# Transformer block: layer norms, windowed attention with sink, gated pooling, MLP

A Trainium2 kernel in Tile, and a series of changes to it. Each change is traced through the code, then its result is given.

`startup` normalises the embeddings, builds K and V with TensorE and stores the scaled embeddings to `RD`, while a `Background` list interleaves layer-norm and split work with the matmuls. `phase1` runs 48 attention steps and spends units of the q, u and g projection stream between their parts through `fill`. `phase2` does pooling, gating, the output projection and the MLP in two groups of six row tiles. Each fp32 product in `three` is three matmuls over high and low halves, and the k, v, q, u, g and attention results leave PSUM through ScalarE or VectorE into `stage` tiles whose stores to DRAM are deferred and then issued on `nc.sync`. Tile derives the semaphores from the accesses to each tile, and slot counts per tag bound how far the engines run ahead.

## The inputs

The reference program's inputs, by name, type and shape:

~~~text
x_prompt: float32 [1, 1024, 1024]
x_sample: float32 [1, 512, 1024]
meta_tokens: float32 [16, 1024]
ln_emb_g: float32 [1024]
ln_emb_b: float32 [1024]
w_in: float32 [1, 1024, 4096]
sink: float32 [1, 16]
w_pool: float32 [1, 4, 128, 128]
pool_scale: float32 [1, 512]
w_bo_attn: float32 [1, 1024, 1024]
w_bo_pool: float32 [1, 512, 1024]
w_out: float32 [1, 1024, 1024]
ln1_g: float32 [1, 1024]
ln1_b: float32 [1, 1024]
w_mlp1: float32 [1, 1024, 4096]
b_mlp1: float32 [1, 4096]
w_mlp2: float32 [1, 4096, 1024]
b_mlp2: float32 [1, 1024]
ln2_g: float32 [1, 1024]
ln2_b: float32 [1, 1024]
~~~

## The kernel

This version passes the check below. Parts that the changes do not touch are left out, as marked.

~~~python
import numpy as np
import concourse.bass as bass
import concourse.tile as tile
from concourse import mybir
F32 = mybir.dt.float32
F32R = mybir.dt.float32r
AF = mybir.ActivationFunctionType
ALU = mybir.AluOpType
PSUM = bass.MemoryType.PSUM
DRAM = bass.MemoryType.DRAM
P = 128
D = 1024
KD = D // P
NMETA = 16
SP_, SS = 1024, 512
NTOK = SP_ + SS
NALL = NMETA + NTOK
NT = NTOK // P
M0 = NTOK
HD = 64
NKV = 4
GQ = 4
WIN = 128
DFF = 4096
ALPHA = float(2.0 ** 0.25)
EPS = 1e-5
NEG = -1.0e30
STAGE = 7
GT = 6
GN = GT * P
CH = GN // 2
SLOPES = [float(np.float32(2.0 ** (-8.0 * (h + 1) / 16))) for h in range(16)]
C_G0, C_B0, C_G1, C_B1, C_BM1, C_PS = 0, 8, 16, 24, 32, 64
NCOL = 68
def f32(ap):
    return ap.bitcast(F32)
class Background:
    def __init__(self):
        self.items = []
    def add(self, gen, every=1, delay=0):
        it = [gen, every, -delay]
        self.items.append(it)
        return it
    def tick(self):
        for it in list(self.items):
            it[2] += 1
            if it[2] >= it[1]:
                it[2] = 0
                if next(it[0], None) is None:
                    if it in self.items:
                        self.items.remove(it)
    def finish(self, it):
        if it in self.items:
            self.items.remove(it)
            for _ in it[0]:
                pass
def run_all(gen):
    for _ in gen:
        pass
class Trunk:
    def __init__(self, tc, a, y_p, y_s):
        self.tc, self.nc, self.a = tc, tc.nc, a
        self.y_p, self.y_s = y_p, y_s
        self.bg = Background()
        self.flip = 0
        self.clock = 0
        self.stage_n = 0
        self.deferred = []
    def pool(self, name, bufs=1, side="left", space=None):
        kw = dict(name=name, bufs=bufs, reuse_waits="tile")
        if space is not None:
            kw["space"] = space
        if space is None:
            kw["side"] = side
        return self.tc.alloc_tile_pool(**kw)
    def mm(self, out, st, mv, start, stop):
        self.nc.tensor.matmul(out, st, mv, start=start, stop=stop)
    def three(self, out, sh, sl, mh, ml, first, last, share_st=True):
        self.mm(out, sh, mh, first, False)
        self.mm(out, sh, ml, False, False)
        self.mm(out, sl, mh, False, last)
        self.clock += 1
        while self.deferred and self.deferred[0][0] <= self.clock:
            self._emit_store()
    def _emit_store(self):
        _, _, _, dst, src = self.deferred.pop(0)
        self.nc.sync.dma_start(dst, src)
    def store(self, kind, dst, src, delay=4):
        self.deferred.append((self.clock + delay, kind, self.stage_n, dst, src))
    def flush(self, kind):
        while any(d[1] == kind for d in self.deferred):
            self._emit_store()
    def hi(self, out, in_):
        self.nc.scalar.copy(out, in_)
    def lo(self, out, x, hi):
        self.nc.vector.tensor_tensor(out, x, f32(hi), op=ALU.subtract)
    def stage(self, shape, name):
        while self.deferred and self.stage_n - self.deferred[0][2] >= STAGE - 3:
            self._emit_store()
        self.stage_n += 1
        return self.p_stage.tile(shape, F32, tag="stage", name=name)
    def evac_copy(self, dst, ps):
        self.flip ^= 1
        if self.flip:
            self.nc.scalar.copy(dst, ps)
        else:
            self.nc.vector.tensor_copy(dst, ps)
    def raw(self, key, src, shape=(P, D)):
        t = self.p_raw.tile([P, D], F32, tag="raw", name=f"raw_{key}")
        v = t if tuple(shape) == (P, D) else t[:, : shape[1]]
        self.nc.sync.dma_start(v, src)
        return t
    def split(self, raw, hl, parts=2, n=D, dst0=0):
        step = n // parts
        for i in range(parts):
            s = slice(i * step, (i + 1) * step)
            d = slice(dst0 + i * step, dst0 + (i + 1) * step)
            self.hi(hl[:, 0, d], raw[:, s])
            self.lo(hl[:, 1, d], raw[:, s], hl[:, 0, d])
            yield 1
    def new_hl(self, key):
        return self.p_hl.tile([P, 2, D], F32R, tag="hl", name=f"hl_{key}")
    def ln_stats(self, x, np_, mv, rs):
        nc = self.nc
        st = self.p_small.tile([P, 2, 6], F32, tag="st", name="st")
        for i in range(2):
            nc.vector.bn_stats(st[:np_, i, :], x[:np_, i * 512:(i + 1) * 512])
        nc.vector.bn_aggr(mv[:np_], st[:np_])
        nc.vector.tensor_scalar(rs[:np_], mv[:np_, 1:2], EPS, None, op0=ALU.add)
        nc.gpsimd.tensor_tensor(rs[:np_], rs[:np_], self.nhalf[:np_], op=ALU.pow)
    def ln_norm(self, out, x, np_, mv, rs, eng="act"):
        if eng == "dve":
            self.nc.vector.tensor_scalar(out[:np_], x[:np_], mv[:np_, 0:1], rs[:np_, 0:1],
                                         op0=ALU.subtract, op1=ALU.mult)
            return
        nm = self.p_small.tile([P, 1], F32, tag="nmr", name="nmr")
        self.nc.vector.scalar_tensor_tensor(nm[:np_], mv[:np_, 0:1], -1.0, rs[:np_, 0:1], op0=ALU.mult, op1=ALU.mult)
        self.nc.scalar.activation(out[:np_], x[:np_], AF.Identity, bias=nm[:np_, 0:1], scale=rs[:np_, 0:1])
    def ln_tiles(self, tiles, cg, cb, dst, tag="t", before=None, eng="act"):
        nc = self.nc
        ms = []
        def norm(i):
            x, r = tiles[i]
            self.ln_norm(x, x, r, *ms[i], eng=eng)
        for i, (x, r) in enumerate(tiles):
            mv = self.p_small.tile([P, 2], F32, tag="mv", name="mv")
            rs = self.p_small.tile([P, 1], F32, tag="rs", name="rs")
# ... lines 148 to 157 left out
        for k in range(KD):
            pt = self.ps.tile([P, 512], F32, tag=tag, name="pt")
# ... lines 160 to 170 left out
    def setup(self):
# ... lines 172 to 179 left out
        self.QT = pd.tile([D, NTOK], F32, name="QT")
        self.KT = pd.tile([NKV * HD, NALL], F32, name="KT")
        self.VD = pd.tile([NALL, NKV * HD], F32, name="VD")
        self.UT = pd.tile([512, NALL], F32, name="UT")
        self.GD = pd.tile([2 * D, NTOK], F32, name="GD")
        self.OT = pd.tile([D, NTOK], F32, name="OT")
        self.RD = pd.tile([NTOK, D], F32, name="RD")
        self.p_h = self.pool("hT")
        self.hT = [self.p_h.tile([P, 2, NALL], F32R, name=f"hT{k}") for k in range(KD)]
    def load_consts(self):
        nc, a, c = self.nc, self.a, self.p_c
        self.cols = c.tile([P, NCOL], F32, name="cols")
        nc.sync.dma_start(self.cols, a["cols"])
        self.ident = c.tile([P, P], F32, name="ident")
        nc.sync.dma_start(self.ident, a["ident"])
        self.nhalf = c.tile([P, 1], F32, name="nhalf")
        nc.gpsimd.memset(self.nhalf, -0.5)
    def load_consts2(self):
        nc, a, c = self.nc, self.a, self.p_c
        self.mask = c.tile([64, GQ], F32, name="mask")
        nc.sync.dma_start(self.mask, a["mask"])
        self.qscale = c.tile([P, KD], F32, name="qscale")
        nc.sync.dma_start(self.qscale, a["qscale"])
        self.invc = c.tile([P, 4, 8], F32, name="invc")
        nc.sync.dma_start(self.invc, a["invc"])
        self.sink = c.tile([P, 16], F32, name="sink")
        nc.sync.dma_start(self.sink, a["sink"].partition_broadcast(P))
        self.nsink = c.tile([P, 16], F32, name="nsink")
        self.wg = c.tile([P, 4, P], F32, name="wg")
        nc.sync.dma_start(self.wg, a["w_pool"])
    def startup(self):
        nc, a = self.nc, self.a
# ... lines 212 to 215 left out
        def load_x(t):
            x = p0.tile([P, D], F32, tag="x", bufs=6, name=f"x{t}")
            src = a["x_prompt"][t * P:(t + 1) * P] if t < 8 else a["x_sample"][(t - 8) * P:(t - 7) * P]
            nc.sync.dma_start(x, src)
            x0[t] = x
        load_x(0)
        load_x(1)
        load_x(2)
        self.load_consts()
        raws = [self.raw("k0", self.win[8]), self.raw("k1", self.win[9])]
        for t in (3, 4, 5):
            load_x(t)
        raws.append(self.raw("va", self.wv[0]))
        rvb = p0.tile([P, D], F32, name="raw_vb")
        nc.sync.dma_start(rvb, self.wv[1])
        raws.append(rvb)
        ag = p0.tile([P, D], F32, name="ag0")
        ab = p0.tile([P, D], F32, name="ab0")
        nc.sync.dma_start(ag, a["ln_emb_g"].partition_broadcast(P))
        nc.sync.dma_start(ab, a["ln_emb_b"].partition_broadcast(P))
        xm = p0.tile([NMETA, D], F32, name="xm")
        hls = [self.new_hl("k0"), self.new_hl("k1"),
               p0.tile([P, 2, D], F32R, name="hl_va"), p0.tile([P, 2, D], F32R, name="hl_vb")]
        def ln_group(c):
            tiles = [(x0[3 * c + i], P) for i in range(3)]
            if c == 3:
                tiles.append((xm, NMETA))
            col0 = 384 * c
            width = sum(r for _, r in tiles)
            def dst(k):
                s = slice(col0, col0 + width)
                return self.hT[k][:, 0, s], self.hT[k][:, 1, s]
            it = self.ln_tiles(tiles, C_G0, C_B0, dst, eng="dve" if c == 0 else "act")
            for n, _ in enumerate(it):
                if n >= len(tiles) and pend:
                    residual(pend.pop(0))
                yield 1
            pend.extend(3 * c + i for i in range(3))
        pend = []
        def residual(t):
            self.flush("r")
            r = p0.tile([P, D], F32, tag="r0", bufs=2, name=f"r0_{t}")
            nc.gpsimd.tensor_tensor(r, x0[t], ag, op=ALU.mult)
            nc.gpsimd.tensor_tensor(r, r, ab, op=ALU.add)
            self.store("r", self.RD[t * P:(t + 1) * P], r, delay=40)
            if t + 6 < NT:
                load_x(t + 6)
        def gemm(c):
            c0, n = 384 * c, 384 if c < 3 else 400
            for m in range(2):
                ps = self.ps.tile([P, 512], F32, tag="g", name="psk")
                for k in range(KD):
                    w = hls[m]
                    s = slice(c0, c0 + n)
                    self.three(ps[:, :n], w[:, 0, k * P:(k + 1) * P], w[:, 1, k * P:(k + 1) * P],
                               self.hT[k][:, 0, s], self.hT[k][:, 1, s], k == 0, k == KD - 1)
                    yield 1
                e = self.stage([P, 512], "ek")
                nc.scalar.copy(e[:, :n], ps[:, :n])
                self.store("k", self.KT[m * P:(m + 1) * P, c0:c0 + n], e[:, :n])
            rows = [((3 * c + i) * P, P) for i in range(3)]
            if c == 3:
                rows = rows + [(M0, NMETA)]
            for r0, r in rows:
                ps = self.ps.tile([P, 512], F32, tag="g", name="psv")
                for k in range(KD):
                    w = hls[2 + k // 4]
                    ws = slice((k % 4) * 256, (k % 4 + 1) * 256)
                    s = slice(r0, r0 + r)
                    self.three(ps[:r, :256], self.hT[k][:, 0, s], self.hT[k][:, 1, s],
                               w[:, 0, ws], w[:, 1, ws], k == 0, k == KD - 1)
                    yield 1
                e = self.stage([P, 512], "ev")
                nc.scalar.copy(e[:r, :256], ps[:r, :256])
                self.store("v", self.VD[r0:r0 + r], e[:r, :256])
        g0 = ln_group(0)
        for _ in range(6):
            next(g0)
        run_all(self.split(raws[0], hls[0]))
        run_all(g0)
        nc.gpsimd.tensor_scalar(ag, ag, ALPHA, 1.0, op0=ALU.mult, op1=ALU.mult)
        nc.gpsimd.tensor_scalar(ab, ab, ALPHA, 1.0, op0=ALU.mult, op1=ALU.mult)
        nc.sync.dma_start(xm, a["meta_tokens"])
        self.load_consts2()
        def splits():
            for i in range(1, 4):
                yield from self.split(raws[i], hls[i])
        self.bg.add(splits(), every=1)
        for c in range(4):
            lg = None
            if c < 3:
                lg = self.bg.add(ln_group(c + 1), every=2)
            for _ in gemm(c):
                self.bg.tick()
            if lg:
                self.bg.finish(lg)
        nc.vector.tensor_scalar(self.nsink, self.sink, -1.0, None, op0=ALU.mult)
        while pend:
            residual(pend.pop(0))
        self.p0 = p0
    def fm_chunks(self, w, chunks, evac, w0=0, nk=KD, half=None):
        for ci, (c0, n) in enumerate(chunks):
            ps = self.ps.tile([P, 512], F32, tag="g", name="psf")
            s = slice(c0, c0 + n)
            for k in range(nk):
                self.three(ps[:, :n], w[:, 0, k * P:(k + 1) * P], w[:, 1, k * P:(k + 1) * P],
                           self.hT[k][:, 0, s], self.hT[k][:, 1, s], k == 0, k == nk - 1)
                if k == nk - 1:
                    evac(ci, c0, n, ps)
                yield 1
    def phase1_units(self):
        nc = self.nc
        c3 = [(512 * i, 512) for i in range(3)]
        c4 = [(384 * i, 384) for i in range(3)] + [(1152, 400)]
        units = []
        def ev_q(m):
            def ev(ci, c0, n, ps):
                e = self.stage([P, 512], "eq")
                nc.scalar.activation(e, ps, AF.Copy, scale=self.qscale[:, m:m + 1])
                self.store("q", self.QT[m * P:(m + 1) * P, c0:c0 + n], e)
            return ev
        def ev_u(m):
            def ev(ci, c0, n, ps):
                e = self.stage([P, 512], "eu")
                self.evac_copy(e[:, :n], ps[:, :n])
                self.store("u", self.UT[m * P:(m + 1) * P, c0:c0 + n], e[:, :n])
            return ev
        def ev_g(m):
            def ev(ci, c0, n, ps):
                e = self.stage([P, 512], "eg")
                self.evac_copy(e, ps)
                self.store("g", self.GD[m * P:(m + 1) * P, c0:c0 + n], e)
            return ev
        for m in range(8):
            units.append((f"q{m}", self.win[m], c3, ev_q(m)))
        for m in range(4):
            units.append((f"u{m}", self.win[12 + m], c4, ev_u(m)))
        for m in range(16):
            units.append((f"g{m}", self.win[16 + m], c3, ev_g(m)))
        return units
    def phase1_stream(self, units, raws, hl0):
        hl = hl0
        for i, (key, src, chunks, ev) in enumerate(units):
            for j in range(i + 1, min(i + 4, len(units))):
                if j not in raws and j <= i + 3:
                    raws[j] = self.raw(units[j][0], units[j][1])
            nxt = sp = None
# ... lines 363 to 368 left out
                        sp = self.split(raws[i + 1], nxt)
                        next(sp)
                    elif n == 9:
                        next(sp)
                yield 1
            hl = nxt
    def attn_pools(self):
        self.p_a = self.pool("attn", side="right")
        self.base = self.p_a.tile([P, 2, 400], F32, name="base")
        self.nc.sync.dma_start(self.base, self.a["base"])
    def attn_kv_load(self, j, s):
        nc, pa = self.nc, self.p_a
        self.flush("k")
        self.flush("v")
        nb = 8 if s == 0 else 4
        t0 = 0 if s == 0 else SP_
        npair = nb // 2
        kr = pa.tile([P, 4 * 272], F32, tag="kraw", name="kraw")
        ks = self.KT[j * HD:(j + 1) * HD]
        for hf in range(2):
            v = kr[hf * 64:(hf + 1) * 64, :npair * 272].rearrange("p (i c) -> p i c", c=272)
            src = ks[:, t0:t0 + nb * P].rearrange("p (i e c) -> p i e c", e=2, c=P)
            nc.sync.dma_start(v[:, :, 0:P], src[:, :, 0])
            nc.sync.dma_start(v[:, :, P + NMETA:272], src[:, :, 1])
            nc.sync.dma_start(v[:, :, P:P + NMETA],
                              ks[:, M0:M0 + NMETA].unsqueeze(1).to_broadcast([HD, npair, NMETA]))
        vr = self.stage([P, 512], "vraw")
        nc.sync.dma_start(vr[:, :nb * HD].rearrange("p (b d) -> p b d", d=HD),
                          self.VD[t0:t0 + nb * P, j * HD:(j + 1) * HD].rearrange("(b p) d -> p b d", p=P))
        vm = pa.tile([P, HD], F32, tag="vmraw", name="vmraw")
        for r in range(8):
            nc.sync.dma_start(vm[r * NMETA:(r + 1) * NMETA, :], self.VD[M0:M0 + NMETA, j * HD:(j + 1) * HD])
        return kr, vr, vm, nb, npair
    def attn_kv_split(self, raw):
        nc, pa = self.nc, self.p_a
        kr, vr, vm, nb, npair = raw
        n = npair * 272
        kst = pa.tile([P, 4 * 272], F32R, tag="kst", bufs=2, name="kst")
        vv = pa.tile([P, 8, P], F32R, tag="vv", bufs=2, name="vv")
        vmm = pa.tile([P, P], F32R, tag="vmm", bufs=2, name="vmm")
        self.hi(kst[:, :n], kr[:, :n])
        nc.vector.tensor_tensor(kst[64:128, :n], kr[64:128, :n], f32(kst[64:128, :n]), op=ALU.subtract)
        r = vr[:, :nb * HD].rearrange("p (b d) -> p b d", d=HD)
        self.hi(vv[:, :nb, 0:HD], r)
        self.lo(vv[:, :nb, HD:P], r, vv[:, :nb, 0:HD])
        self.hi(vmm[:, 0:HD], vm)
        self.lo(vmm[:, HD:P], vm, vmm[:, 0:HD])
        return kst, vv, vmm
    class Step:
        pass
    def attn_steps(self):
        steps = []
        for j in range(NKV):
            for s in range(2):
                nb = 8 if s == 0 else 4
                for b in range(nb):
                    st = Trunk.Step()
                    st.j, st.s, st.b, st.nb = j, s, b, nb
                    st.tok = (0 if s == 0 else SP_) + b * P
# ... lines 428 to 444 left out
    def a_load_q(self, st):
        nc = self.nc
        self.flush("q")
        q = self.stage([P, 512], "qraw")
        src = self.QT[st.j * 256:(st.j + 1) * 256, st.tok:st.tok + P].rearrange("(h d) t -> d h t", d=HD)
        for hf in range(2):
            nc.sync.dma_start(q[hf * 64:(hf + 1) * 64].rearrange("p (h t) -> p h t", t=P), src)
        st.qraw = q
    def a_split_q(self, st):
        st.q = self.p_a.tile([P, 2, 512], F32R, tag="q", bufs=2, name="qhl")
        self.hi(st.q[:, 0], st.qraw)
        self.lo(st.q[:, 1], st.qraw, st.q[:, 0])
    def a_S(self, st, h):
        nc = self.nc
        if h == 0:
            st.S = self.p_a.tile([P, GQ, 400], F32, tag="S", bufs=2, name="S")
            st.mx = self.p_small.tile([P, GQ], F32, tag="mx", bufs=2, name="mx")
        ps = self.ps.tile([P, 512], F32, tag="s", name="pss")
        mv = st.kst[:, st.k0:st.k0 + st.n]
        for i in range(2):
            self.mm(ps[:, :st.n], st.q[:, i, h * P:(h + 1) * P], mv, i == 0, i == 1)
        nc.vector.tensor_tensor_reduce(st.S[:, h, :st.n], ps[:, :st.n], self.base[:, st.var, st.o0:st.o0 + st.n],
                                       SLOPES[4 * st.j + h], -3.0e38, op0=ALU.add, op1=ALU.max,
                                       accum_out=st.mx[:, h:h + 1])
    def a_softmax(self, st):
        nc = self.nc
        js = slice(4 * st.j, 4 * st.j + 4)
        nm = self.p_small.tile([P, GQ], F32, tag="nm", bufs=2, name="nm")
        den = self.p_small.tile([P, GQ], F32, tag="den", bufs=2, name="den")
        es = self.p_small.tile([P, GQ], F32, tag="es", bufs=2, name="es")
        rr = self.p_small.tile([P, GQ], F32, tag="rr", bufs=2, name="rr")
        nc.vector.scalar_tensor_tensor(nm, st.mx, -1.0, self.nsink[:, js], op0=ALU.mult, op1=ALU.min)
        nc.vector.tensor_tensor(es, self.sink[:, js], nm, op=ALU.add)
        nc.scalar.activation(es, es, AF.Exp)
        for h in range(GQ):
            nc.scalar.activation(st.S[:, h, :st.n], st.S[:, h, :st.n], AF.Exp, bias=nm[:, h:h + 1],
                                 accum_out=den[:, h:h + 1])
        st.den, st.es, st.rr = den, es, rr
    def a_softmax2(self, st):
        nc = self.nc
        den, es, rr = st.den, st.es, st.rr
        nc.vector.tensor_tensor(den, den, es, op=ALU.add)
        nc.vector.reciprocal(rr, den)
        st.pm = self.p_small.tile([P, GQ * NMETA], F32, tag="pm", bufs=2, name="pm")
        nc.vector.tensor_tensor(st.pm.rearrange("p (h m) -> p h m", m=NMETA),
                                st.S[:, :, st.meta:st.meta + NMETA],
                                rr.unsqueeze(2).to_broadcast([P, GQ, NMETA]), op=ALU.mult)
        for h in range(GQ):
            nc.gpsimd.tensor_scalar(st.S[:, h, :st.n], st.S[:, h, :st.n], rr[:, h:h + 1], 1.0,
                                    op0=ALU.mult, op1=ALU.mult)
        st.pt = {}
    def a_T(self, st, c):
        nc = self.nc
        if c >= len(st.blk):
            return
        blk, o = st.blk[c]
        ps = self.ps.tile([P, 512], F32, tag="t", name="ptt")
        for h in range(GQ):
            nc.tensor.transpose(ps[:, h * P:(h + 1) * P], st.S[:, h, o:o + P], self.ident)
        pt = self.p_a.tile([P, 2, 512], F32R, tag=f"pt{c}", name=f"pt{c}")
        self.hi(pt[:, 0], ps)
        self.lo(pt[:, 1], ps, pt[:, 0])
        st.pt[c] = pt
    def a_Tm(self, st):
        nc = self.nc
        ps = self.ps.tile([P, 512], F32, tag="t", name="ptm")
        nc.tensor.transpose(ps[:64, :P], st.pm, self.ident)
        d = self.stage([P, 512], "dm")
        nc.vector.tensor_tensor(d[:64].rearrange("p (h t) -> p h t", t=P),
                                ps[:64, :P].unsqueeze(1).to_broadcast([64, GQ, P]),
                                self.mask.unsqueeze(2).to_broadcast([64, GQ, P]), op=ALU.mult)
        mt = self.p_a.tile([P, 512], F32R, tag="mt", name="mt")
        self.hi(mt[:64], d[:64])
        nc.vector.tensor_tensor(mt[64:128], d[:64], f32(mt[:64]), op=ALU.subtract)
        st.mt = mt
    def a_PV(self, st):
        nc = self.nc
        ps = self.ps.tile([P, 512], F32, tag="o", name="pso")
        n = len(st.blk)
        for c in range(n):
            blk = st.blk[c][0]
            for i in range(2):
                self.mm(ps, st.vv[:, blk, :], st.pt[c][:, i], c == 0 and i == 0, False)
        self.mm(ps, st.vmm, st.mt, False, True)
        tmp = self.stage([64, 512], "otmp")
        nc.scalar.copy(tmp, ps[64:128])
        o = self.stage([64, 512], "o")
        nc.vector.tensor_tensor(o, ps[:64], tmp, op=ALU.add)
        self.store(
            "o", self.OT[st.j * 256:(st.j + 1) * 256, st.tok:st.tok + P].rearrange("(h d) t -> d h t", d=HD),
            o.rearrange("p (h t) -> p h t", t=P))
    def phase1(self):
# ... lines 537 to 540 left out
        def alloc(shape, dt, tag, name):
            return orig(shape, dt, tag=tag, name=name, bufs=bufs[tag])
# ... lines 543 to 557 left out
        def fill(n):
            nonlocal done
            for _ in range(n):
                if next(stream, None) is not None:
                    done += 1
        fill(24)
        self.flush("r")
        self.p0.release()
        self.attn_pools()
        steps = self.attn_steps()
        kvraw = self.attn_kv_load(0, 0)
        fill(24)
        self.a_load_q(steps[0])
        kv = self.attn_kv_split(kvraw)
        fill(6)
        self.a_split_q(steps[0])
        fill(2)
        prev = None
        kvnext = kv
        tail = 48
        for i, st in enumerate(steps + [None]):
            if st is not None:
                if st.b == 0:
                    kv = kvnext
                st.kst, st.vv, st.vmm = kv
            left = total - tail - done
            nf = max(left // (len(steps) - i + 1), 0) if i < len(steps) else 8
            nf0 = nf
            if i + 1 < len(steps):
                self.a_load_q(steps[i + 1])
                if st.b == 0:
                    nj = (st.j, 1) if st.s == 0 else (st.j + 1, 0)
                    kvraw = self.attn_kv_load(*nj) if nj[0] < NKV else None
            def f(n):
                nonlocal nf
                n = min(n, nf)
                fill(n)
                nf -= n
            if st is not None:
                self.a_S(st, 0)
                f(1)
                self.a_S(st, 1)
                f(1)
                self.a_S(st, 2)
                f(1)
                self.a_S(st, 3)
                self.a_softmax(st)
            f(1)
            if prev is not None:
                self.a_T(prev, 0)
                f(1)
                self.a_T(prev, 1)
            if st is not None:
                self.a_softmax2(st)
            f(2)
            if prev is not None:
                self.a_T(prev, 2)
            f(1)
            if prev is not None:
                self.a_Tm(prev)
            f(1)
            if i + 1 < len(steps):
                self.a_split_q(steps[i + 1])
            f(1)
            if prev is not None:
                self.a_PV(prev)
            if st is not None and st.b == 2 and kvraw is not None:
                kvnext = self.attn_kv_split(kvraw)
            f(nf)
            prev = st
        self.p_a.release()
        self.phase2_right()
        o0 = self.bg.add(self.prep_o(0), every=2)
        for _ in stream:
            self.bg.tick()
        self.bg.finish(o0)
        self.p_h.release()
        self.ps_pool.release()
    def phase2_right(self):
        self.p_r = self.pool("r2", side="right")
        self.L1 = self.p_r.tile([P, KD, 2, GN], F32R, name="L1")
        self.NU = 4
    def u_tile(self, shape, name, dt=F32):
        return self.p_r.tile(shape, dt, tag="u", bufs=self.NU, name=name)
    def prep_o(self, g):
        nc = self.nc
        self.flush("o")
        pend = []
        def use():
            k, s, o = pend.pop(0)
            self.hi(self.L1[:, k, 0, s], o[:, :CH])
            self.lo(self.L1[:, k, 1, s], o[:, :CH], self.L1[:, k, 0, s])
        for k in range(KD):
            for q in range(2):
                if len(pend) == 3:
                    use()
                o = self.stage([P, 512], "oraw")
                c0 = g * GN + q * CH
                nc.sync.dma_start(o[:, :CH], self.OT[k * P:(k + 1) * P, c0:c0 + CH])
                pend.append((k, slice(q * CH, (q + 1) * CH), o))
                yield 1
        while pend:
            use()
            yield 1
    def prep_pool(self, g, y):
        self.flush("u")
        yield from self._prep_pool(g, y)
    def _prep_pool(self, g, y):
# ... lines 666 to 671 left out
        pieces = [(gi, w) + sg for gi, w in enumerate((2, 4, 8, 16)) for sg in segs]
        add = lambda o, x, z: nc.gpsimd.tensor_tensor(o, x, z, op=ALU.add)
        def load(gi, w, loads, n, end, o0):
            W = self.stage([P, 512], "pw")
            for c, u0, ln in loads:
                nc.sync.dma_start(W[:, c:c + ln], self.UT[gi * P:(gi + 1) * P, u0:u0 + ln])
            if end:
                nc.gpsimd.memset(W[:, n + 8:n + 16], 0.0)
            return W
        def window(W, gi, w, loads, n, end, o0):
# ... lines 682 to 685 left out
            lo_, hi_, sh, ww = 1, nw, 1, 4
            while ww <= w:
                l2, h2 = lo_ + sh, hi_ - sh
                add(oth[:, l2:h2], cur[:, l2 - sh:h2 - sh], cur[:, l2 + sh:h2 + sh])
                cur, oth = oth, cur
                lo_, hi_, sh, ww = l2, h2, sh * 2, ww * 2
            main = n - 8 if end else n
            nc.gpsimd.tensor_scalar(cur[:, 8:8 + main], cur[:, 8:8 + main], 1.0 / w, 1.0,
                                    op0=ALU.mult, op1=ALU.mult)
            if end:
                t8 = slice(8 + main, 8 + n)
                nc.gpsimd.tensor_tensor(cur[:, t8], cur[:, t8], self.invc[:, gi], op=ALU.mult)
            nc.gpsimd.tensor_tensor(cur[:, 8:8 + n], cur[:, 8:8 + n], W[:, 8:8 + n], op=ALU.subtract)
            return cur
        def product(cur, gi, w, loads, n, end, o0):
            dst = y(gi)
            ps = self.ps.tile([P, 512], F32, tag="t", name="psw")
            self.mm(ps[:, :n], self.wg[:, gi], cur[:, 8:8 + n], True, True)
            f = self.stage([P, 512], "yf")
            nc.scalar.activation(f[:, :n], ps[:, :n], AF.Copy, scale=self.cols[:, C_PS + gi:C_PS + gi + 1])
            nc.scalar.copy(dst[:, 0, o0:o0 + n], f[:, :n])
            self.lo(dst[:, 1, o0:o0 + n], f[:, :n], dst[:, 0, o0:o0 + n])
        W = load(*pieces[0])
        cur = None
        for i in range(len(pieces) + 1):
            yield 1
            if cur is not None:
                product(cur, *pieces[i - 1])
            if i < len(pieces):
                cur = window(W, *pieces[i])
            if i + 1 < len(pieces):
                W = load(*pieces[i + 1])
# ... lines 718 to 736 left out
    def raw_upto(self, i):
        while self.raw_n < len(self.seq) and self.raw_n <= i:
            k, src = self.seq[self.raw_n]
            self.raw_t[k] = self.raw(k, src)
            self.raw_n += 1
    def take(self, key):
        i = self.seq_i[key]
        self.raw_upto(i)
        t = self.raw_t.pop(key)
        return t
    def took(self, key):
        self.raw_upto(self.seq_i[key] + 3)
    def split_key(self, key, parts=2, hl=None):
        t = self.take(key)
        if hl is None:
            hl = self.new_hl(key)
        self.hl[key] = hl
        for _ in self.split(t, hl, parts):
            yield 1
        self.took(key)
    def split_w2(self, g, c, h):
        for i in range(2):
            key = f"w2{g}_{c}_{h}_{i}"
            t = self.take(key)
            for q in range(2):
                hl = self.p_r.tile([P, 2, 512], F32R, tag="u", bufs=self.NU, name=f"hl_{key}_{q}")
                self.hl[(g, c, h, 2 * i + q)] = hl
                run_all(self.split(t[:, q * 512:(q + 1) * 512], hl, 1, n=512))
                yield 1
            self.took(key)
    def tick(self):
        self.bg.tick()
    def fm2(self, w, w0, nk, mov, ps_list, cols):
        for ps, s in zip(ps_list, cols):
            for k in range(nk):
                self.three(ps[:, :CH], w[:, 0, w0 + k * P:w0 + (k + 1) * P], w[:, 1, w0 + k * P:w0 + (k + 1) * P],
                           mov(k)[:, 0, s], mov(k)[:, 1, s], k == 0, k == nk - 1)
                self.tick()
    def g_ps(self, name):
        return self.ps.tile([P, 512], F32, tag="g", name=name)
    def need(self, key):
        it = self.pending.pop(key, None)
        if it is not None:
            self.bg.finish(it)
        return self.hl.pop(key)
    def want(self, key, every=3, gen=None, hl=None):
        if key not in self.hl and key not in self.pending:
            self.pending[key] = self.bg.add(gen if gen is not None else self.split_key(key, hl=hl), every=every)
    def p2(self, g):
        nc = self.nc
        cs = [slice(0, CH), slice(CH, GN)]
        gsl = slice(g * GN, (g + 1) * GN)
        self.flush("g")
        gq = [m for m in range(16)] if g == 0 else [8 + m for m in range(8)] + list(range(8))
        gt = {}
        def gate_load(i):
            if i < 16:
                t = self.u_tile([P, GN], "gate")
                nc.sync.dma_start(t, self.GD[gq[i] * P:(gq[i] + 1) * P, gsl])
                gt[gq[i]] = t
        def gate(m):
            gate_load(gq.index(m) + 2)
            t = gt.pop(m)
            nc.scalar.activation(t, t, AF.Sigmoid)
            return t
        gate_load(0)
        gate_load(1)
        def t1(m):
            return self.acc[:, m * GN:(m + 1) * GN]
# ... lines 806 to 843 left out
    def mix(self, m, s, p, sg, t1):
        nc = self.nc
        nc.vector.tensor_tensor(sg[:, s], p[:, :CH], sg[:, s], op=ALU.mult)
        nc.vector.tensor_tensor(sg[:, s], sg[:, s], t1[:, s], op=ALU.add)
        d = self.mixed(m)
        self.hi(d[:, 0, s], sg[:, s])
        self.lo(d[:, 1, s], sg[:, s], d[:, 0, s])
# ... lines 851 to 886 left out
        def dst(k):
            return self.L1[:, k, 0, c0:c0 + 384], self.L1[:, k, 1, c0:c0 + 384]
        def merge(t):
            for h in range(2):
                hs = slice(h * 512, (h + 1) * 512)
                nc.vector.tensor_tensor(rt[t][:, hs], rt[t][:, hs], banks[2 * t + h], op=ALU.add)
# ... lines 893 to 897 left out
    def residual2(self, ps_i, rt):
        nc = self.nc
        for i in range(3):
            ac = self.acc[:, (3 * ps_i + i) * D:(3 * ps_i + i + 1) * D]
            for q in range(2):
                s = slice(q * 512, (q + 1) * 512)
                nc.gpsimd.tensor_tensor(ac[:, s], rt[i][:, s], self.rows["ag1"][:, s], op=ALU.mult)
                nc.gpsimd.tensor_tensor(ac[:, s], ac[:, s], self.rows["c1"][:, s], op=ALU.add)
                yield 1
    def hid(self, c, i):
        return self.hidm[:, (c % 2) * 4 + i]
# ... lines 909 to 926 left out
    def mlp2_half(self, g, c, h):
        nc = self.nc
        ws = [self.hl.pop((g, c, h, i)) for i in range(4)]
        for t in range(GT):
            ps = self.mlp2_tile(c, t, ws)
            ac = self.acc[:, t * D + h * 512:t * D + (h + 1) * 512]
            nc.vector.tensor_tensor(ac, ac, ps, op=ALU.add)
    def mlp2_tile(self, c, t, ws):
        ts = slice(t * P, (t + 1) * P)
        ps = self.g_ps("m2")
        for k in range(4):
            x = self.hid(c, k)
            self.three(ps, x[:, 0, ts], x[:, 1, ts], ws[k][:, 0], ws[k][:, 1], k == 0, k == 3)
            self.tick()
        return ps
    def mlp2_last(self, g):
# ... lines 943 to 947 left out
        for t in range(GT):
            st = self.p_small.tile([P, 2, 6], F32, tag="st", name="st2")
# ... lines 950 to 963 left out
    def ln2a(self, t, st, parts):
        nc = self.nc
        ac = self.acc[:, t * D:(t + 1) * D]
        mv = self.p_small.tile([P, 2], F32, tag="mv", name="mv2")
        rs = self.p_small.tile([P, 1], F32, tag="rs", name="rs2")
        nm = self.p_small.tile([P, 1], F32, tag="nmr", name="nm2")
# ... lines 970 to 974 left out
        for i in range(parts):
            a = ac[:, i * n:(i + 1) * n]
            nc.scalar.activation(a, a, AF.Identity, bias=nm[:, 0:1], scale=rs[:, 0:1])
    def ln2b(self, g, t, parts, eng):
        nc = self.nc
        gt = g * GT + t
        dst = self.y_p[gt * P:(gt + 1) * P] if gt < 8 else self.y_s[(gt - 8) * P:(gt - 7) * P]
        n = D // parts
        for i in range(parts):
            s = slice(i * n, (i + 1) * n)
            a = self.acc[:, t * D + i * n:t * D + (i + 1) * n]
            nc.vector.tensor_tensor(a, a, self.rows["g2"][:, s], op=ALU.mult)
            eng.tensor_tensor(a, a, self.rows["b2"][:, s], op=ALU.add)
            self.store("y", dst[:, s], a, delay=6)
    def mlp(self, g, its, accs):
# ... lines 990 to 997 left out
        for m in range(lag):
            if m == 1:
                self.want(f"w1{g}_{lag}")
            self.mlp1_unit(g, m, [1])
            self.hl.pop(f"w1{g}_{m}")
        for m in range(lag, 32):
            self.need_keep(f"w1{g}_{m}")
# ... lines 1005 to 1015 left out
            self.mlp1_unit(g, m, [0, 1])
            self.hl.pop(f"w1{g}_{m}")
            if m % 2 and m < 31:
                c, h = (m // 4, 0) if m % 4 == 3 else (m // 4 - 1, 1)
                if c >= 0:
                    self.need2(("w2", g, c, h))
                    self.mlp2_half(g, c, h)
                    if g == 0 and (c, h) == (6, 1):
                        self.pool_it = self.bg.add(self.prep_pool(1, lambda k: self.hidm[:, k]), every=6)
        self.need2(("w2", g, 7, 0))
# ... lines 1026 to 1028 left out
    def prep_o1(self):
        self.bg.finish(self.pool_it)
        self.want("bp1_0", every=4)
        yield from self.prep_o(1)
    def need_keep(self, key):
        it = self.pending.pop(key, None)
        if it is not None:
            self.bg.finish(it)
        if key not in self.hl:
            run_all(self.split_key(key))
    def need2(self, k):
        it = self.pending.pop(k, None)
        if it is not None:
            self.bg.finish(it)
        if (k[1], k[2], k[3], 0) not in self.hl:
            run_all(self.split_w2(*k[1:]))
    def phase2(self):
# ... lines 1046 to 1051 left out
        self.ps.tile = lambda shape, dt, tag, name: orig_pool.tile(shape, dt, tag=tag, name=name, bufs=bufs[tag])
        pl = self.pool("l2", side="left")
        self.hidm = pl.tile([P, 8, 2, GN], F32R, name="hidm")
        self.acc = pl.tile([P, GT * D], F32, name="acc")
        py = self.pool("y0", side="left")
        y0 = py.tile([P, 4, 2, GN], F32R, name="y0")
# ... lines 1058 to 1066 left out
        for n, src in (("ag1", "ln1_g"), ("c1", "ln1_b"), ("g2", "ln2_g"), ("b2", "ln2_b")):
            rows[n] = pr.tile([P, D], F32, name=n)
            nc.sync.dma_start(rows[n], a[src].partition_broadcast(P))
        for q in range(2):
            bm = self.stage([P, 512], "bm2")
            s = slice(q * 512, (q + 1) * 512)
            nc.sync.dma_start(bm, a["b_mlp2"][s].partition_broadcast(P))
            nc.gpsimd.tensor_scalar(rows["c1"][:, s], rows["c1"][:, s], ALPHA, 1.0, op0=ALU.mult, op1=ALU.mult)
            nc.gpsimd.tensor_tensor(rows["c1"][:, s], rows["c1"][:, s], bm, op=ALU.add)
        nc.gpsimd.tensor_scalar(rows["ag1"], rows["ag1"], ALPHA, 1.0, op0=ALU.mult, op1=ALU.mult)
        self.rows = rows
        self.hlx = pr.tile([P, 2, D], F32R, name="hlx")
# ... lines 1079 to 1082 left out
        self.mlp(1, *self.out_proj(1))
        self.flush("y")
        pr.release()
        pl.release()
        orig_pool.release()
        self.p_r.release()
        for p in (self.p_d, self.p_stage, self.p_hl, self.p_raw, self.p_small, self.p_c):
            p.release()
    def build(self):
        self.build_stream()
        self.phase1()
        self.phase2()
def kernel(**inputs):
# ... lines 1096 to 1139 left out
        qs[64:, m] = 0.125 / SLOPES[2 * m + 1]
    arrays["qscale"] = qs
    invc = np.zeros((P, 4, 8), np.float32)
    for gi, w in enumerate((2, 4, 8, 16)):
        for i in range(8):
            invc[:, gi, i] = 1.0 / min(w, w // 2 + 8 - i)
    arrays["invc"] = invc
    nc = bacc.Bacc("TRN2", target_bir_lowering=False, num_devices=1)
    a = {n: nc.dram_tensor(n, v.shape, F32, kind="ExternalInput").ap() for n, v in arrays.items()}
    y_p = nc.dram_tensor("y_prompt", (SP_, D), F32, kind="ExternalOutput").ap()
    y_s = nc.dram_tensor("y_sample", (SS, D), F32, kind="ExternalOutput").ap()
    with tile.TileContext(nc) as tc:
        with tc.manual_schedule():
            Trunk(tc, a, y_p, y_s).build()
    r = run_bass_kernel_spmd(nc, [arrays], core_ids=[0])
    res = r.results[0]
    return res["y_prompt"].reshape(1, SP_, D), res["y_sample"].reshape(1, SS, D)
~~~

## The check

Each version is built for the chip and then run in the instruction-level simulator with its race detector on. The run must end, and the outputs must be finite and agree with the reference within bounds. A version can fail by a data race (a PSUM bank conflict among them), a semaphore race, a deadlock, NaN or inf, wrong values, a read of memory that it has not written, or a refusal by the build. The simulator fills memory that was never written with NaN and refuses most reads of bytes that still belong to an earlier tile. Tile gives a tile its slot at its first write; tiles of one tag take their slots in the order in which the code first writes them, while other ready work may be reordered; a deadlock over slots is found when the kernel is built.

## Change 1, to the kernel above

~~~diff
--- before.py
+++ after.py
@@ -595,34 +595,30 @@
                 nf -= n
             if st is not None:
                 self.a_S(st, 0)
-                f(1)
                 self.a_S(st, 1)
                 f(1)
                 self.a_S(st, 2)
                 f(1)
                 self.a_S(st, 3)
                 self.a_softmax(st)
-            f(1)
-            if prev is not None:
-                self.a_T(prev, 0)
-                f(1)
-                self.a_T(prev, 1)
-            if st is not None:
-                self.a_softmax2(st)
             f(2)
             if prev is not None:
-                self.a_T(prev, 2)
-            f(1)
-            if prev is not None:
-                self.a_Tm(prev)
-            f(1)
+                self.a_PV(prev)
+            if st is None:
+                break
+            f(2)
             if i + 1 < len(steps):
                 self.a_split_q(steps[i + 1])
+            self.a_softmax2(st)
+            if st.b == 2 and kvraw is not None:
+                kvnext = self.attn_kv_split(kvraw)
+            f(nf - 3)
+            self.a_T(st, 0)
+            self.a_T(st, 1)
+            f(2)
+            self.a_T(st, 2)
             f(1)
-            if prev is not None:
-                self.a_PV(prev)
-            if st is not None and st.b == 2 and kvraw is not None:
-                kvnext = self.attn_kv_split(kvraw)
+            self.a_Tm(st)
             f(nf)
             prev = st
         self.p_a.release()
@@ -1149,8 +1145,7 @@
     y_p = nc.dram_tensor("y_prompt", (SP_, D), F32, kind="ExternalOutput").ap()
     y_s = nc.dram_tensor("y_sample", (SS, D), F32, kind="ExternalOutput").ap()
     with tile.TileContext(nc) as tc:
-        with tc.manual_schedule():
-            Trunk(tc, a, y_p, y_s).build()
+        Trunk(tc, a, y_p, y_s).build()
     r = run_bass_kernel_spmd(nc, [arrays], core_ids=[0])
     res = r.results[0]
     return res["y_prompt"].reshape(1, SP_, D), res["y_sample"].reshape(1, SS, D)
~~~

The attention loop now issues `a_PV(prev)` early, runs `a_T` and `a_Tm` for the current step in the same iteration, breaks after the last `a_PV`, and drops `tc.manual_schedule()`. Two things are to be checked: whether `a_PV(prev)` finishes reading `pt0` to `pt2` and `mt` before the current step rewrites their slots, and whether the `stage` tiles can always obtain slots in written order under Tile's own scheduling.

`self.p_a = self.pool("attn", side="right")` takes the default `bufs=1`, so `pt0`, `pt1`, `pt2` and `mt` have one slot each. In an iteration the code reaches `self.a_PV(prev)` before `self.a_T(st, 0)` and `self.a_Tm(st)`. The matmuls on `st.pt[c][:, i]` and `st.mt` are the last readers of the old tiles and precede the new first writes, so Tile grants each slot only after those reads. The extra pass with `st` None does the last `a_PV` and breaks.

`stage` emits a deferred store once `self.stage_n - self.deferred[0][2] >= STAGE - 3`, which is 4. When tile N is taken, tiles whose stores are not yet issued, `dm` and `otmp` lie among the four tiles before it. One `qraw`, loaded and split in one iteration, and one `vraw`, held from `b == 0` to `b == 2`, can be older: six of `STAGE = 7`. Slots go in code order, and the earliest unscheduled instruction has all its producers and all earlier last readers behind it, so it always finds a slot, however other work is reordered.

Verdict: it passes the check.

Result: the version passed the check.

## Change 2, on top of change 1

~~~diff
--- before.py
+++ after.py
@@ -490,8 +490,9 @@
                                 st.S[:, :, st.meta:st.meta + NMETA],
                                 rr.unsqueeze(2).to_broadcast([P, GQ, NMETA]), op=ALU.mult)
         for h in range(GQ):
-            nc.gpsimd.tensor_scalar(st.S[:, h, :st.n], st.S[:, h, :st.n], rr[:, h:h + 1], 1.0,
-                                    op0=ALU.mult, op1=ALU.mult)
+            eng = nc.gpsimd if h < 2 else nc.vector
+            eng.tensor_scalar(st.S[:, h, :st.n], st.S[:, h, :st.n], rr[:, h:h + 1], 1.0,
+                              op0=ALU.mult, op1=ALU.mult)
         st.pt = {}
     def a_T(self, st, c):
         nc = self.nc
~~~

In `a_softmax2`, the in-place scaling of `st.S` by `rr` stays on `nc.gpsimd` for heads 0 and 1 and moves to `nc.vector` for heads 2 and 3. Two things are to be checked: whether the `st.pm` product reads the meta columns of `st.S` before either engine scales them, and whether each transpose in `a_T` waits for the engine that scaled its head.

In `a_softmax2` the `nc.vector.tensor_tensor` that fills `st.pm` stands before the loop and reads `st.S[:, :, st.meta:st.meta + NMETA]` for all four heads. The four scalings write `st.S` later in the code. Tile records a write after a read for each: the two on `nc.gpsimd` and the two on `nc.vector` wait for the product's completion. `st.pm` therefore carries the factor `rr` once. All of them also depend on the `reciprocal` that writes `rr`.

One head is 400 fp32 values, bytes 1600h to 1600h + 1599 of the tile's row in each partition, so the engines write disjoint bytes. `a_T` makes one transpose per head, coded after the scalings, and Tile ties heads 0 and 1 to `nc.gpsimd` and heads 2 and 3 to `nc.vector`.

The Trainium skill's page "VectorE: DVE Perf Modes" warns of outputs that partially overlap their input when two ports split a tensor. Here source and destination coincide exactly, so each port overwrites only positions that it has already read.

Verdict: it passes the check.

Result: the version passed the check.

## Change 3, to the kernel above

~~~diff
--- before.py
+++ after.py
@@ -595,7 +595,6 @@
                 nf -= n
             if st is not None:
                 self.a_S(st, 0)
-                f(1)
                 self.a_S(st, 1)
                 f(1)
                 self.a_S(st, 2)
@@ -1149,8 +1148,7 @@
     y_p = nc.dram_tensor("y_prompt", (SP_, D), F32, kind="ExternalOutput").ap()
     y_s = nc.dram_tensor("y_sample", (SS, D), F32, kind="ExternalOutput").ap()
     with tile.TileContext(nc) as tc:
-        with tc.manual_schedule():
-            Trunk(tc, a, y_p, y_s).build()
+        Trunk(tc, a, y_p, y_s).build()
     r = run_bass_kernel_spmd(nc, [arrays], core_ids=[0])
     res = r.results[0]
     return res["y_prompt"].reshape(1, SP_, D), res["y_sample"].reshape(1, SS, D)
~~~

One `f(1)` between the first two `a_S` calls is removed, and `build()` runs under Tile's own scheduling instead of `tc.manual_schedule()`. Two things are to be checked: whether the `stage` tag's slots can always be released and reassigned in first-write order while other ready work is reordered, and whether the `S` and `pt` slots are rewritten only after the earlier step's transposes and `a_PV` have read them.

Every `eq`, `eu`, `eg` and `o` tile calls `self.store` directly after it is filled, which records its own `stage_n`. `stage` emits recorded stores once they are `STAGE - 3`, that is 4, allocations old, so at a new allocation open stores belong to the four preceding tiles only. `dm` is read out before the next allocation and `otmp` before the next but one. One `qraw` and one `vraw` may be older, giving six live tiles of `STAGE = 7`. Tiles of the tag are first written in code order, so the earliest unscheduled instruction finds a slot free, and every release before it is already schedulable. The dropped `f(1)` leaves its unit to `f(nf)`.

`S` has `bufs=2`. Iteration i takes the slot of step i - 2, whose transposes are all coded in iteration i - 1. Each `pt` tag has one slot from the pool's `bufs=1`: iteration i writes it in `a_T(prev, c)`, after iteration i - 1 coded the `a_PV` that reads the old one. Tile hands over both slots only when those TensorE reads are done.

Verdict: it passes the check.

Result: the version passed the check.

## Change 4, to the kernel above

~~~diff
--- before.py
+++ after.py
@@ -258,8 +258,6 @@
             nc.gpsimd.tensor_tensor(r, x0[t], ag, op=ALU.mult)
             nc.gpsimd.tensor_tensor(r, r, ab, op=ALU.add)
             self.store("r", self.RD[t * P:(t + 1) * P], r, delay=40)
-            if t + 6 < NT:
-                load_x(t + 6)
         def gemm(c):
             c0, n = 384 * c, 384 if c < 3 else 400
             for m in range(2):
@@ -305,6 +303,9 @@
             lg = None
             if c < 3:
                 lg = self.bg.add(ln_group(c + 1), every=2)
+                if c < 2:
+                    for t in range(3 * c + 6, 3 * c + 9):
+                        load_x(t)
             for _ in gemm(c):
                 self.bg.tick()
             if lg:
~~~

The `load_x(t + 6)` call leaves `residual`, and the same tiles are loaded three at a time at the start of chunks 0 and 1, before `gemm(c)` is traced. Two things are to be checked: whether each new `x` tile's slot can be released by its earlier tile's `residual` when the load is issued, and whether `r0` stores on `nc.sync` can proceed alongside those loads.

Tag `x` has `bufs=6`, and tiles 0 to 5 fill it. At `c == 0` the code puts `load_x(6)`, `load_x(7)` and `load_x(8)` on `nc.sync` before `gemm(0)` ticks `ln_group(1)`, whose loop calls `residual(0)`, `residual(1)` and `residual(2)`. Tile t is freed by the `nc.gpsimd` product of `x0[t]` and `ag`. Tiles 6 to 8 keep their slots, because `ln_group(2)` reads them.

Tag `r0` has `bufs=2`. `residual(0)` and `residual(1)` take both slots and free tiles 0 and 1, so two loads proceed. `load_x(8)` needs tile 2, hence `residual(2)`, hence an `r0` slot. That slot returns only after a store to `RD`, and every such store is emitted after `load_x(8)`. Under `tc.manual_schedule()` the `nc.sync` order stands, and the Trainium skill's page "DMA: Bandwidth & Descriptors" places a DMA's wait on the issuing sequencer before dispatch. So the load waits for `residual(2)`, `residual(2)` for the first store, and that store for the load: a deadlock.

Verdict: it deadlocks.

Result: the version deadlocked.

~~~text
DeadlockException: Deadlock detected!
Tile r0_2_358 (needed by I-359, InstTensorTensor from kernel.py::258) is waiting for a slot of tag 'r0' of pool 'start' (bufs=2); all of that tag's slots are held by r0_0_318, r0_1_339.
Tile x8_246 (needed by I-247, InstDMACopy from kernel.py::219) is waiting for a slot of tag 'x' of pool 'start' (bufs=6); all of that tag's slots are held by x2_102, x3_114, x4_116, x5_118, x6_242, x7_244.
If the tiles on a line above must be live at the same time, raise bufs= for their tag or give some of them another tag.
  line 1152, in kernel: with tile.TileContext(nc) as tc:
~~~

## Change 5, to the kernel above

~~~diff
--- before.py
+++ after.py
@@ -305,13 +305,14 @@
             lg = None
             if c < 3:
                 lg = self.bg.add(ln_group(c + 1), every=2)
+                if c < 2:
+                    for t in range(3 * c + 6, 3 * c + 9):
+                        load_x(t)
             for _ in gemm(c):
                 self.bg.tick()
             if lg:
                 self.bg.finish(lg)
         nc.vector.tensor_scalar(self.nsink, self.sink, -1.0, None, op0=ALU.mult)
-        while pend:
-            residual(pend.pop(0))
         self.p0 = p0
     def fm_chunks(self, w, chunks, evac, w0=0, nk=KD, half=None):
         for ci, (c0, n) in enumerate(chunks):
@@ -332,19 +333,19 @@
             def ev(ci, c0, n, ps):
                 e = self.stage([P, 512], "eq")
                 nc.scalar.activation(e, ps, AF.Copy, scale=self.qscale[:, m:m + 1])
-                self.store("q", self.QT[m * P:(m + 1) * P, c0:c0 + n], e)
+                nc.sync.dma_start(self.QT[m * P:(m + 1) * P, c0:c0 + n], e)
             return ev
         def ev_u(m):
             def ev(ci, c0, n, ps):
                 e = self.stage([P, 512], "eu")
                 self.evac_copy(e[:, :n], ps[:, :n])
-                self.store("u", self.UT[m * P:(m + 1) * P, c0:c0 + n], e[:, :n])
+                nc.sync.dma_start(self.UT[m * P:(m + 1) * P, c0:c0 + n], e[:, :n])
             return ev
         def ev_g(m):
             def ev(ci, c0, n, ps):
                 e = self.stage([P, 512], "eg")
                 self.evac_copy(e, ps)
-                self.store("g", self.GD[m * P:(m + 1) * P, c0:c0 + n], e)
+                nc.sync.dma_start(self.GD[m * P:(m + 1) * P, c0:c0 + n], e)
             return ev
         for m in range(8):
             units.append((f"q{m}", self.win[m], c3, ev_q(m)))
@@ -378,8 +379,6 @@
         self.nc.sync.dma_start(self.base, self.a["base"])
     def attn_kv_load(self, j, s):
         nc, pa = self.nc, self.p_a
-        self.flush("k")
-        self.flush("v")
         nb = 8 if s == 0 else 4
         t0 = 0 if s == 0 else SP_
         npair = nb // 2
~~~

Grouped `load_x` calls are added beside those in `residual`, the final `residual` loop and the `k` and `v` flushes are removed, and `q`, `u` and `g` stores are issued immediately. Two things are to be checked: whether every row of `RD` is written before it is read, and whether each added `load_x` can obtain one of the six `x` slots where it stands.

`residual(t)` stores row tile t of `RD`, 128 by 1024, for an index popped from `pend`, a local list of `startup`. `ln_group(c)` pops inside its loop and runs `pend.extend(3 * c + i for i in range(3))` only after the loop ends. `ln_group(3)` is the last group, so it appends 9, 10 and 11 when its own pops are over, and the deleted `while pend:` was what drained them. Rows 1152 to 1535 of `RD` stay unwritten. `self.p0.release()` drops the `x` and `r0` tiles, so phase 2 has this residual through `RD` alone.

The added load of tile 6 waits for `residual(0)`, which finds a free `r0` slot. `residual(0)` then calls `load_x(6)` again and replaces `x0[6]` before `ln_group(2)` starts, so the added tile has no reader and frees its slot when its DMA ends. Tiles 7 and 8 can pass through that slot, and tiles 9 to 11 do likewise behind `residual(3)`. The build therefore completes, and the read of row tiles 9 to 11 returns the NaN fill.

Verdict: it produces NaN or inf.

Result: the version produced NaN or inf.

~~~text
NonfiniteError: RD_83 has 131072 nan elements, 100%
~~~
